# A change to a kernel

A Trainium2 kernel in raw Bass. Each change is traced through the code before it is run; then its result is given, and at the end why.

## The inputs

From the reference program:

~~~python
D_MODEL = 1024
BATCH = 1
SEQ = 256
DEPTH = 1
HEAD_DIM = 64
N_NSA_HEADS = 8
N_NSA_KV = 2
NSA_REP = N_NSA_HEADS // N_NSA_KV
N_FOX_HEADS = 4
N_SB_HEADS = 4
D_NSA = N_NSA_HEADS * HEAD_DIM
D_FOX = N_FOX_HEADS * HEAD_DIM
D_SB = N_SB_HEADS * HEAD_DIM
D_MIX = D_NSA + D_FOX + D_SB
N_NSA_BRANCH = 3
CMP_LEN = 32
CMP_STRIDE = 16
CMP_HIDDEN = 128
SEL_LEN = 64
SEL_TOPK = 16
WINDOW = 512
Q_BLOCK = 128
N_EXPERTS = 32
TOP_K = 4
D_EXPERT = D_MODEL
SWIGLU_LIMIT = 7.0
SWIGLU_ALPHA = 1.702
MOE_BLOCK = 256
DEEPNORM_ALPHA = (2 * DEPTH) ** 0.25
DEEPNORM_BETA = (8 * DEPTH) ** -0.25
LN_EPS = 1e-5
RMS_EPS = 1e-6
NEG_INF = -1e30
FORGET_BIAS_INIT = 3.0
COL_NSA_Q = D_NSA
COL_NSA_KV = N_NSA_BRANCH * 2 * N_NSA_KV * HEAD_DIM
COL_NSA_GATE = N_NSA_BRANCH * N_NSA_HEADS
COL_FOX_QKV = 3 * D_FOX
COL_FOX_F = N_FOX_HEADS
COL_SB_QKV = 3 * D_SB
OFF_NSA_KV = COL_NSA_Q
OFF_NSA_GATE = OFF_NSA_KV + COL_NSA_KV
OFF_FOX_QKV = OFF_NSA_GATE + COL_NSA_GATE
F32 = jnp.float32
~~~

The reference program's inputs, by name, type and shape:

~~~text
x: float32 [1, 256, 1024]
w_in: float32 [1, 1024, 2844]
b_in: float32 [1, 2844]
cmp_pos_k: float32 [1, 32, 64]
cmp_pos_v: float32 [1, 32, 64]
cmp_w1_k: float32 [1, 2048, 128]
cmp_w2_k: float32 [1, 128, 64]
cmp_w1_v: float32 [1, 2048, 128]
cmp_w2_v: float32 [1, 128, 64]
g_out: float32 [1, 1024]
w_out: float32 [1, 1024, 1024]
ln1_g: float32 [1, 1024]
ln1_b: float32 [1, 1024]
router_w: float32 [1, 1024, 32]
router_b: float32 [1, 32]
w_gate_up: float32 [1, 32, 1024, 2048]
b_gate_up: float32 [1, 32, 2048]
w_down: float32 [1, 32, 1024, 1024]
b_down: float32 [1, 32, 1024]
ln2_g: float32 [1, 1024]
ln2_b: float32 [1, 1024]
~~~

## The kernel

This version passes the check below. Parts that the changes do not touch are left out, as marked.

~~~python
from contextlib import ExitStack
import concourse.bass as bass
from concourse import mybir
ALU = mybir.AluOpType
ACT = mybir.ActivationFunctionType
AX = mybir.AxisListType
F32 = mybir.dt.float32
BF16 = mybir.dt.bfloat16
U32 = mybir.dt.uint32
I32 = mybir.dt.int32
P = 128
TOKENS = 256
TB = TOKENS // P
D = 1024
KT = D // P
DH = 64
CMP_LEN, CMP_STRIDE, CMP_BLOCKS = 32, 16, 16
N_EXPERTS = 32
TOP_K = 4
PAIRS = N_EXPERTS // 2
IN_ORDER = 3
SLOTS = 64
XSLOTS = 32
MAX_EXTRA = (TOKENS - SLOTS) // XSLOTS
EXPERTS_PADDED = N_EXPERTS + 2
GU_CHUNKS = 4
DN_CHUNKS = 4
assert KT == 2 * GU_CHUNKS == 2 * DN_CHUNKS
ALPHA = 2.0 ** 0.25
SCALE = DH ** -0.5
LN_EPS, RMS_EPS = 1e-5, 1e-6
LIMIT, SWIGLU_ALPHA = 7.0, 1.702
MASKED = -1e30
NOT_ROUTED = -4096.0
N_ROWS, G_OUT_COL = 57, 49
GELU_C = 0.7978845608028654
C_Q, C_KC, C_VC, C_KS, C_VS, C_KW, C_VW, C_GATE = 0, 512, 640, 768, 896, 1024, 1152, 1280
C_FQ, C_FK, C_FV, C_FF, C_BQ, C_BK, C_BV, D_IN = 1304, 1560, 1816, 2072, 2076, 2332, 2588, 2844
V_SEL, V_WIN, V_GATE, V_FOX, V_F, V_SB, V_COLS = 0, 128, 256, 280, 536, 540, 796
W_IN_GROUPS = [(C_KC, C_KS), (C_KS, C_FQ), (0, C_KC), (C_FQ, C_FV), (C_FV, C_BQ), (C_BQ, C_BV), (C_BV, D_IN)]
def slope(head):
    return 2.0 ** (-8.0 * (head + 1) / 8)
def hybrid_layer(nc, x, w_in, b_in, pos_k, pos_v, w1_k, w2_k, w1_v, w2_v, g_out, w_out, ln1_g, ln1_b,
                 router_w, router_b, w_gu, b_gu, w_dn, b_dn, ln2_g, ln2_b, out):
    with ExitStack() as ctx:
        def sb(name, cols, dt=F32):
            return ctx.enter_context(nc.sbuf_tensor(name, [P, cols], dt))
        def sem(name):
            return ctx.enter_context(nc.semaphore(name))
        GU = KT * 2 * D
        WB = sb("WB", 2 * GU + KT * D)
        reg_b, reg_a, reg_dn = WB[:, 0:GU], WB[:, GU:2 * GU], WB[:, 2 * GU:2 * GU + KT * D]
        gu_slot = [reg_a.rearrange("p (k n) -> p k n", k=KT), reg_b.rearrange("p (k n) -> p k n", k=KT)]
        dn_slot = reg_dn.rearrange("p (k n) -> p k n", k=KT)
        def dn_rows(e, k, n, last=False):
            if e == 1 and k < 2:
                return dn_odd[:, k:k + n, :]
            return (dn_last if last else dn_slot)[:, k:k + n, :]
# ... lines 59 to 67 left out
        def w_cols(grp, k, c, n):
            a = W_IN_GROUPS[grp][0]
            return w_in_g[grp][:, k, c - a:c - a + n]
        wo_sb = dn_slot
        def carver(region):
            at = [0]
            def take(cols, **shape):
                a = region[:, at[0]:at[0] + cols]
                at[0] += cols
                if shape:
                    names = " ".join(shape)
                    a = a.rearrange(f"p ({names}) -> p {names}", **shape)
                return a
            return take
        X = sb("X", TB * D)
# ... lines 83 to 86 left out
        bgu = S1[:, KT * TOKENS:KT * TOKENS + 512]
        S2 = sb("S2", 6400)
# ... lines 89 to 114 left out
        CT = take(TB * P, b=TB, t=P)
        oh = take(TB * P, b=TB, s=P)
        sel = take(2 * SLOTS, e=2, s=SLOTS)
# ... lines 118 to 122 left out
        K = sb("K", 1142)
# ... lines 124 to 126 left out
        pidx = take(4)
# ... lines 128 to 141 left out
        ecnt = take(2)
        row1 = take(16)
        before = take(2 * P)
# ... lines 145 to 149 left out
        QUARTER = GU // GU_CHUNKS
# ... lines 151 to 163 left out
        V = take(TB * V_COLS, b=TB, c=V_COLS)
# ... lines 165 to 168 left out
        L = [take(768) for _ in range(3)]
        PT = [take(768) for _ in range(2)]
# ... lines 171 to 176 left out
        VCZ = take(512, h=8, d=DH)
# ... lines 178 to 197 left out
        def first_keys(a):
            return a.rearrange("p (h c) -> p h c", h=2)[:, :, 0:256]
        def last_keys(a):
            return a.rearrange("p (h c) -> p h c", h=2)[:, :, 256:384]
# ... lines 202 to 220 left out
        PB = [ctx.enter_context(nc.psum_tensor(f"PB{i}", [P, 512], F32)) for i in range(8)]
# ... lines 222 to 230 left out
        s_gul = [[sem(f"s_gul{e}{c}") for c in range(GU_CHUNKS)] for e in range(2)]
# ... lines 232 to 242 left out
        NL = len(outputs) - 2
# ... lines 244 to 257 left out
        NU = len(units)
        NSA = 8
# ... lines 260 to 266 left out
        def need(eng, what):
            n, v = ready[what]
            eng.wait_ge(s[n], v)
        def chain(eng, name):
            n = [0]
            def link(ins):
                n[0] += 1
                ins.then_inc(s[name], 1)
                eng.wait_ge(s[name], n[0])
            return link
        @block.sync
        def _(sp_):
# ... lines 279 to 281 left out
            for i, (a, b) in enumerate(W_IN_GROUPS):
# ... lines 283 to 286 left out
                if i == 1:
                    for c, n, at, _ in toks.values():
                        sp.dma_start(bV[:, at:at + n], b_in[0:1, c:c + n].broadcast_to([P, n])).then_inc(s["bv_ld"], 16)
            gu_v = w_gu[0].rearrange("e (h p m) n -> e p h m n", p=P, h=2)
            dn_v = w_dn[0].rearrange("e (h p m) n -> e p h m n", p=P, h=2)
            def load_gu(i, par, c):
                kk = KT // GU_CHUNKS
                src = gu_v[2 * i + par] if isinstance(i, int) else gu_v[bass.ds(2 * i + par, 1)].rearrange("e p h m n -> (e p) h m n")
                sp.dma_start(gu_slot[par][:, kk * c:kk * c + kk, :], src[:, c // 2, 2 * (c % 2):2 * (c % 2) + 2, :]).then_inc(s_gul[par][c], 16)
            def load_dn(i, par, c):
                kk = KT // DN_CHUNKS
                src = dn_v[2 * i + par] if isinstance(i, int) else dn_v[bass.ds(2 * i + par, 1)].rearrange("e p h m n -> (e p) h m n")
                sp.dma_start(dn_rows(par, kk * c, kk, isinstance(i, int) and 2 * i + par == N_EXPERTS - 1), src[:, c // 2, 2 * (c % 2):2 * (c % 2) + 2, :]).then_inc(s_dnl[par][c], 16)
            def count_extra_blocks(e):
                n = sp.value_load(nx[0:1, e:e + 1] if isinstance(e, int) else nx[0:1, bass.ds(e, 1)], min_val=0, max_val=MAX_EXTRA)
                sp.reg_add(xcount, xcount, n)
            def use_by_extra_blocks(c):
                return sp.snap(sp.snap(xcount, min_val=0, max_val=96) * 4 + (c + 1), min_val=1, max_val=4 * 97)
# ... lines 305 to 316 left out
            for t, src in ((lng, ln1_g), (lnb, ln1_b)):
                sp.dma_start(t, src[0:1, :].broadcast_to([P, D])).then_inc(s["ln_ld"], 16)
            sp.dma_start(rw.rearrange("p (h m) e -> p h m e", h=2),
                         router_w[0].rearrange("(h p m) e -> p h m e", p=P, h=2)).then_inc(s["ln_ld"], 16)
# ... lines 321 to 336 left out
            load_dn(0, 1, 0)
            def next_gu(i, par, chunks=range(GU_CHUNKS)):
                for c in chunks:
                    xc = use_by_extra_blocks(c)
                    sp.wait_ge(s["guc"], i * (2 * GU_CHUNKS) + (par * GU_CHUNKS + c + 1))
                    sp.wait_ge(s["xguc"], xc)
                    load_gu(i + 1, par, c)
            def next_dn(i, par, chunks=range(1, DN_CHUNKS)):
                for c in chunks:
                    xc = use_by_extra_blocks(c)
                    sp.wait_ge(s["dn_used"], i * (2 * DN_CHUNKS) + (par * DN_CHUNKS + c + 1))
                    sp.wait_ge(s["xdnc"], xc)
                    if c == 0:
                        load_dn(i + 1, par, c)
                    else:
                        load_dn(i + par, 1 - par, c)
# ... lines 353 to 374 left out
            count_extra_blocks(N_EXPERTS - 2)
            sp.wait_ge(s["guc"], (N_EXPERTS - 1) * GU_CHUNKS)
            sp.wait_ge(s["xguc"], use_by_extra_blocks(GU_CHUNKS - 1))
            for c in range(1, DN_CHUNKS):
                load_dn(PAIRS - 1, 1, c)
            for t, src in ((fg, ln2_g), (fb, ln2_b)):
                sp.dma_start(t, src[0:1, :].broadcast_to([P, D])).then_inc(s["ln2_ld"], 16)
            for b in range(TB):
                for h in range(2):
# ... lines 384 to 453 left out
            def reciprocal_deviation(n):
                pool.wait_ge(s["lnstat"], n + 1)
                o = 24 + 4 * (n % 2)
                pool.tensor_tensor(st[:, o + 2:o + 3], st[:, o + 1:o + 2], half[:, 0:1], ALU.pow).then_inc(s["lnp"], 1)
# ... lines 458 to 462 left out
        def _(act):
# ... lines 464 to 478 left out
            for n in range(4):
                act.dma_start(bgu[32 * n:32 * n + N_EXPERTS, :], b_gu[0][:, 512 * n:512 * n + 512]).then_inc(s["bgu_ld"], 16)
            for b in (1, 3):
                act.wait_ge(s["xt_ps"], b + 1)
# ... lines 483 to 486 left out
            def bias_copy(dst, src, name, p0, p1):
                return act.activation(dst, src, ACT.Identity, bias=cols[p0:p1, bcol[name]:bcol[name] + 1])
# ... lines 489 to 513 left out
            def exps(u):
                act.wait_ge(s["ttr"], u + 1)
                l = L[u % 3]
                for c, (a, b) in enumerate(((0, 128), (128, 256), (256, 512), (512, 768))):
                    ins = act.activation(l[:, a:b], l[:, a:b], ACT.Exp, bias=nmx[u % 3][:, c:c + 1],
                                         accum_out=sm[u % 3][:, c:c + 1])
                ins.then_inc(s["exp"], 1)
            def pta(u):
                act.wait_ge(s["pts"], 2 * u + 1)
                if u >= 2:
                    act.wait_ge(s["pv"], u - 1)
                act.activation(PT[u % 2][:, 0:384], PB[4][:, 0:384], ACT.Copy).then_inc(s["pta"], 1)
            def squares(i):
                kind, r = o_order[i]
                last = {"nsa": 2 * r + 2, "fox": 9 + r, "sb": NU + 1 + r}[kind]
                act.wait_ge(s["pv"], last)
                ps = PB[6 + i % 2][:, 0:256]
                g = {"nsa": 0, "fox": 1, "sb": 2}[kind]
                first = r == 0
                if not first:
                    act.wait_ge(s["ssq_acc"], sum(1 for k, rr_ in o_order[:i] if rr_ > 0))
                link(act.activation(ssq[:, g, :] if first else sq, ps, ACT.Square))
                act.activation(oT[:, i, :], ps, ACT.Copy, scale=cols[:, G_OUT_COL + i:G_OUT_COL + i + 1]).then_inc(s["oscaled"], 1)
# ... lines 537 to 590 left out
            def slots_to_sbuf(h, bank, n):
                act.wait_ge(s["ga"], n)
                act.activation(xg[:, 4 * h:4 * h + 4, :].rearrange("p k s -> p (k s)"), PB[bank][:, :], ACT.Copy)\
                   .then_inc(s["xg_ok"], 1)
# ... lines 595 to 598 left out
            def extra_slots():
                act.reg_add(xcount, xcount, 1)
                xc = act.snap(xcount, min_val=1, max_val=96)
                act.wait_ge(s["xga"], xc)
                act.activation(xrows, PB[7][:, 0:256], ACT.Copy).then_inc(s["xgs"], 1)
                act.wait_ge(s["xgt"], xc)
                act.activation(yx[:, 0:KT * XSLOTS], PB[7][:, 256:512], ACT.Copy).then_inc(s["xxg"], 1)
            def extra_sigmoid():
                act.wait_ge(s["xgok"], act.snap(xcount, min_val=1, max_val=96))
                act.activation(act_x[0:64, :], gt[0:64, :], ACT.Gelu_apprx_sigmoid).then_inc(s["xsig"], 1)
            def extra_act_copy():
                xc = act.snap(xcount, min_val=1, max_val=96)
                act.wait_ge(s["xct"], xc)
                act.activation(CTx[:, :, :].rearrange("p b t -> p (b t)"), PB[7][:, 0:256], ACT.Copy)\
                   .then_inc(s["xctd"], 1)
                act.wait_ge(s["xat"], xc)
                act.activation(actTx[:, :, :].rearrange("p c s -> p (c s)"), PB[6][:, 0:256], ACT.Copy)\
                   .then_inc(s["xactT"], 1)
            def extra_outputs():
                act.wait_ge(s["xdnc"], act.snap(act.snap(xcount, min_val=0, max_val=96) * 4 + DN_CHUNKS, min_val=1, max_val=4 * 97))
                act.activation(yx, PB[6][:, :], ACT.Copy).then_inc(s["xyd"], 1)
            def sigmoid(n):
                act.wait_ge(s["g_ok"], n)
                act.activation(act_sb, gt, ACT.Gelu_apprx_sigmoid).then_inc(s["sig"], 1)
            def act_columns(bank, n):
                act.wait_ge(s["at"], n)
                act.activation(actT[:, :, :].rearrange("p c s -> p (c s)"), PB[bank][:, :], ACT.Copy)\
                   .then_inc(s["actT"], 1)
            def combine_weights(n):
                act.wait_ge(s["ct"], n)
                act.wait_ge(s["comb"], n)
                act.activation(CT[:, :, :].rearrange("p b t -> p (b t)"), PB[6][:, 0:256], ACT.Copy)\
                   .then_inc(s["ct_sb"], 1)
            def expert_output(e, n, bank=7):
                act.wait_ge(s["dn_used"], n * DN_CHUNKS)
                act.activation(ysb[64 * e:64 * e + 64, 1, :], PB[bank][64:128, :], ACT.Copy).then_inc(s["ysb_ok"], 1)
            def extra_blocks(t):
                n = act.value_load(nx[0:1, t:t + 1] if isinstance(t, int) else nx[0:1, bass.ds(t, 1)], min_val=0,
                                   max_val=MAX_EXTRA)
                with act.If(n > 0):
                    with act.Fori(0, n):
                        extra_slots()
                        extra_sigmoid()
                        extra_act_copy()
                        extra_outputs()
                act.nop()
# ... lines 645 to 670 left out
        def _(pe):
            mm_, tr = pe.matmul, pe.transpose
            def every_fourth(a, m):
                return a.rearrange("p (q m) -> p m q", m=4)[:, m, :]
            def mm(o, l, r, start, stop):
                return mm_(o, l, r, start=start, stop=stop, skip_group_check=True)
# ... lines 677 to 688 left out
            pe.wait_ge(s["xt_sb"], 4)
            def stay_busy(bank, n):
                for _ in range(n):
                    mm(bank[:, 0:2 * P], ident, before, True, True)
# ... lines 693 to 761 left out
            def transposes(u):
                pe.wait_ge(s["scaled"], u + 1)
                l = L[u % 3]
                for h in range(2):
                    if u >= 1:
                        pe.wait_ge(s["pta" if h == 0 else "ptb"], u)
                    elif h == 0:
                        pe.wait_ge(s["pct_sb"], 1)
# ... lines 770 to 797 left out
            def gate_sums():
                pe.wait_ge(s["logf"], 1)
                pe.wait_ge(s["tables"], 11)
                pe.wait_ge(s["ttr"], NSA)
                mm(PB[3][:, 0:4], le_ones[:, 0:P], lf[:, 0, :], True, True)
                mm(PB[3][:, 4:8], le_ones[:, P:256], lf[:, 0, :], False, False)
                mm(PB[3][:, 4:8], le_ones[:, 0:P], lf[:, 1, :], False, True).then_inc(s["clq"], 1)
            def gate_rows():
                pe.wait_ge(s["clq_sb"], 1)
                pe.wait_ge(s["logf"], 3)
                for h in range(4):
                    ps = PB[2 + h // 2][:, 256 * (h % 2):256 * (h % 2) + 256]
                    mm(ps, lfb[:, 0, h, :], le_ones, h % 2 == 0, False)
                    ins = mm(ps[:, P:256], lfb[:, 1, h, :], le_ones[:, 0:P], False, True)
                ins.then_inc(s["fb_ps"], 1)
# ... lines 813 to 830 left out
            def sb_scores(j):
                for b in range(TB):
                    for h in range(2):
                        d = slice(DH * h, DH * h + DH)
                        ins = mm(PB[h][:, 256 * b:256 + P * b], bk[d, j, P * b:P * b + P], bq[d, j, P * b:256], b == 0, True)
                ins.then_inc(s["zs"], 1)
            def sb_sums(j):
                pe.wait_ge(s["spm"], j + 1)
                v0 = PB[2 * j + 1][:, :].rearrange("p (h t) -> p h t", h=2)
                v1 = PB[2 * j][:, 0:256].rearrange("p (h t) -> p h t", h=2)
                mm(v0, neg_ge, first_keys(sp[j]), True, False)
                mm(v0[:, :, P:256], le_ones[:, P:256], last_keys(sp[j]), False, True)
                mm(v1, neg_ge, last_keys(sp[j]), True, True).then_inc(s["incl"], 1)
            def sb_values(j):
                i = 6 + j
                pe.wait_ge(s["oscaled"], i - 1)
                pe.wait_ge(s["aexp"], j + 1)
                for h in range(2):
                    c = V_SB + P * j + DH * h
                    o = PB[6 + i % 2][64 * h:64 * h + 64, :]
                    mm(o[:, 0:256], V[:, 0, c:c + DH], zm[j][:, 384 * h:384 * h + 256], True, False)
                    ins = mm(o[:, P:256], V[:, 1, c:c + DH], zm[j][:, 384 * h + 256:384 * h + 384], False, True)
                ins.then_inc(s["pv"], 1)
            def group_squares(g):
                pe.wait_ge(s["ssq_acc"], (3, 4, 5)[g])
                if g > 0:
                    pe.wait_ge(s["rms_in"], g)
                for b in range(TB):
                    mm(PB[0][:, 2 * g + b:2 * g + b + 1], ssq[:, g, P * b:P * b + P], ones1, g == 0 and b == 0,
                       True).then_inc(s["ssqm"], 1)
# ... lines 861 to 912 left out
            for b in range(TB):
                if b == 1:
                    stay_busy(PB[3], 5)
                for h in range(2):
                    pe.wait_ge(s["x1ok"], 2 * b + h + 1)
                    if b == 1 and h == 0:
                        pe.wait_ge(s["ymix"], 12)
                    for k in range(4):
# ... lines 921 to 925 left out
                if b == 0:
                    pe.wait_ge(s["ymix"], 11)
                stay_busy(PB[3], 1)
                for k in range(KT):
                    if k % 4 == 0:
                        pe.wait_ge(s["x1tsb"], 2 * b + k // 4 + 1)
                    q = 32 * (k % 4)
                    ins = mm(PB[b][q:q + 32, 0:P], rw[:, k, :], x1T[:, k, P * b:P * b + P], k < 4, k >= 4)
                ins.then_inc(s["lgp"], 1)
                pe.wait_ge(s["lgc"], b + 1)
                mm(PB[b][:, 256:256 + N_EXPERTS], lgT[:, b, :], fold, True, True).then_inc(s["lgt"], 1)
            pe.wait_ge(s["route"], 1)
            mm(PB[2][:, 0:32], before[:, 0:P], msk[:, 0, :], True, False)
            mm(PB[2][:, 32:64], before[:, P:256], msk[:, 0, :], False, False)
            mm(PB[2][:, 64:96], before[:, P:256], msk[:, 0, :], False, False)
            stay_busy(PB[3], 2)
            pe.wait_ge(s["route"], 2)
            mm(PB[2][:, 32:64], before[:, 0:P], msk[:, 1, :], False, False)
            mm(PB[2][:, 64:96], before[:, P:256], msk[:, 1, :], False, True).then_inc(s["cntp"], 1)
            stay_busy(PB[3], 2)
            acc = lambda b, h: PB[2 * b + h]
            def gather(h, bank, parts=range(4)):
                for k in parts:
                    for b in range(TB):
                        ins = mm(PB[bank][:, P * k:P * k + P], x_sb[:, b, P * (4 * h + k):P * (4 * h + k) + P],
                                 oh[:, b, :], k == 0 and b == 0, b == TB - 1)
                if k == 3:
                    ins.then_inc(s["ga"], 1)
            def combine(parts=range(4)):
                for n in parts:
                    b, h = n // 2, n % 2
                    ins = mm(acc(b, h)[:, :], CT[:, b, :], ysb[:, h, :], False, False)
                if n == 3:
                    ins.then_inc(s["comb"], 1)
            def gate_up_chunk(c, e):
                for k in range(2 * c, 2 * c + 2):
                    for n in range(4):
                        ins = mm(PB[4 + n // 2][64 * (n % 2):64 * (n % 2) + 64, :], xg[:, k, 64 * e:64 * e + 64],
                                 gu_slot[e][:, k, 512 * n:512 * n + 512], k == 0, False)
                return ins
            def extra_gate_up_chunk(c, e):
                for k in range(2 * c, 2 * c + 2):
                    for n in range(4):
                        ins = mm(PB[6][32 * n:32 * n + 32, :], xgx[:, k % 2, k // 2, :],
                                 gu_slot[e][:, k, 512 * n:512 * n + 512], k == 0, False)
                return ins
            def gate_up_bias(e):
                for n in range(4):
                    ins = mm(PB[4 + n // 2][64 * (n % 2):64 * (n % 2) + 64, :], sel[32 * n:32 * n + 32, e, :],
                             bgu[32 * n:32 * n + 32, :], False, True)
                return ins
            def extra_gate_up_bias(e):
                for n in range(4):
                    ins = mm(PB[6][32 * n:32 * n + 32, :], sel[32 * n:32 * n + 32, e, 0:XSLOTS],
                             bgu[32 * n:32 * n + 32, :], False, True)
                return ins
            def gate_up(e, loaded, n):
                for c in range(GU_CHUNKS):
                    pe.wait_ge(s_gul[e][c], 16 * loaded)
                    gate_up_chunk(c, e).then_inc(s["guc"], 1)
                pe.wait_ge(s["oht"], n)
                gate_up_bias(e).then_inc(s["gu"], 1)
            def down_chunk(c, e, last=False):
                rows_ = actT_last if last else actT
                bank = PB[4 if last else 7]
                for k in range(2 * c, 2 * c + 2):
                    for h in range(2):
                        ins = mm(bank[64 * h:64 * h + 64, :], rows_[:, k % 4, 64 * (k // 4):64 * (k // 4) + 64],
                                 dn_rows(e, k, 1, last)[:, 0, 512 * h:512 * h + 512], k == 0, k == KT - 1)
                return ins
            def extra_down_chunk(c, e, last):
                for k in range(2 * c, 2 * c + 2):
                    for h in range(2):
                        r = 64 * h + 32 * (k % 2)
                        ins = mm(PB[6][r:r + 32, :], actTx[:, k % 4, 32 * (k // 4):32 * (k // 4) + 32],
                                 dn_rows(e, k, 1, last)[:, 0, 512 * h:512 * h + 512], k < 2, k >= KT - 2)
                return ins
            def down(e, loaded, n, between=None):
                last = isinstance(n, int) and n == N_EXPERTS
                pe.wait_ge(s["actT"], n)
                if not last:
                    pe.wait_ge(s["ysb_ok"], n)
                    pe.wait_ge(s["ysb_dv"], n)
                for c in range(DN_CHUNKS):
                    pe.wait_ge(s_dnl[e][c], 16 * loaded)
                    down_chunk(c, e, last).then_inc(s["dn_used"], 1)
                    if between is not None:
                        between(c)
            def act_transposes(n):
                pe.wait_ge(s["act"], n)
                for c in range(4):
                    ins = tr(PB[5][:, P * c:P * c + P], every_fourth(act_sb, c), ident)
                ins.then_inc(s["at"], 1)
            def weight_transposes():
                for b in range(TB):
                    ins = tr(PB[6][:, P * b:P * b + P], ohw[:, b, :], ident)
                ins.then_inc(s["ct"], 1)
            pe.wait_ge(s["ohs"], 1)
            gather(0, 6)
            gather(1, 7)
            def expert_weight_transposes():
                pe.wait_ge(s["wts_ok"], 1)
                for r in range(4):
                    ins = mm(PB[1][32 * r:32 * r + 32, 0:P], lg[:, r // 2, :], ident, True, True)
                ins.then_inc(s["wt_ps"], 1)
            def expert_biases():
                pe.wait_ge(s["nx_ok"], 1)
                for r in range(4):
                    b, h = r // 2, r % 2
                    ins = mm(acc(b, h)[:, :], CT[32 * r:32 * r + 32, 0, :], ysb[32 * r:32 * r + 32, h, :], True, False)
                ins.then_inc(s["comb"], 1)
            xcount = pe.alloc_register("pe_extra_blocks")
            pe.reg_mov(xcount, 0)
            def extra_gather():
                pe.reg_add(xcount, xcount, 1)
                xc = pe.snap(xcount, min_val=1, max_val=96)
                pe.wait_ge(s["xoh"], xc)
                for b in range(TB):
                    for q in range(4):
                        ins = mm(PB[7][32 * q:32 * q + 32, 0:256], ohx[:, b, :], x_sb[:, b, 256 * q:256 * q + 256],
                                 b == 0, b == TB - 1)
                ins.then_inc(s["xga"], 1)
                pe.wait_ge(s["xgs"], xc)
# ... lines 1049 to 1052 left out
            def extra_act_transposes():
                xc = pe.snap(xcount, min_val=1, max_val=96)
                pe.wait_ge(s["xact"], pe.snap(xc + 1, min_val=2, max_val=97))
                for b in range(TB):
                    ins = tr(PB[7][:, P * b:P * b + P], ohwx[:, b, :], ident)
                ins.then_inc(s["xct"], 1)
                for c in range(4):
                    ins = tr(PB[6][:, 64 * c:64 * c + 64], every_fourth(act_x[0:64, :], c), ident[0:64, 0:64])
                ins.then_inc(s["xat"], 1)
            def extra_combine():
                xc = pe.snap(xcount, min_val=1, max_val=96)
                pe.wait_ge(s["xyd"], xc)
                for b in range(TB):
                    for h in range(2):
                        mm(acc(b, h)[:, :], CTx[64 * h:64 * h + 64, b, :], yx[64 * h:64 * h + 64, :], False, False)
            def extra_blocks(e, loaded, t, slots_copied, weights_copied, outputs_copied):
                count = pe.value_load(nx[0:1, t:t + 1] if isinstance(t, int) else nx[0:1, bass.ds(t, 1)], min_val=0,
                                      max_val=MAX_EXTRA)
                with pe.If(count > 0):
                    with pe.Fori(0, count):
                        pe.wait_ge(s["ysb_ok"], outputs_copied + 1)
                        pe.wait_ge(s["ysb_dv"], outputs_copied + 1)
                        pe.wait_ge(s["ct_sb"], weights_copied)
                        pe.wait_ge(s["xg_ok"], slots_copied)
                        extra_gather()
                        for c in range(GU_CHUNKS):
                            extra_gate_up_chunk(c, e).then_inc(s["xguc"], 1)
                        extra_gate_up_bias(e).then_inc(s["xgu"], 1)
                        extra_act_transposes()
                        xc = pe.snap(xcount, min_val=1, max_val=96)
                        pe.wait_ge(s["xctd"], xc)
                        pe.wait_ge(s["xactT"], xc)
                        for c in range(DN_CHUNKS):
                            pe.wait_ge(s_dnl[e][c], 16 * loaded)
                            extra_down_chunk(c, e, isinstance(t, int) and t == N_EXPERTS - 1).then_inc(s["xdnc"], 1)
                        extra_combine()
                pe.nop()
            expert_weight_transposes()
            pe.wait_ge(s["xg_ok"], 2)
            pe.wait_ge(s["bgu_ld"], 64)
            gate_up(0, 1, 1)
            pe.wait_ge(s["ysb_ok"], 1)
            pe.wait_ge(s["bdn_ld"], 64)
            expert_biases()
            extra_blocks(0, 1, 0, 2, 0, 0)
            weight_transposes()
            act_transposes(1)
            with pe.Fori(0, PAIRS - 1) as i:
                down(0, i + 1, 2 * i + 1)
                gate_up(1, i + 1, 2 * i + 2)
                pe.wait_ge(s["ct_sb"], i + 1)
                extra_blocks(1, i + 1, 2 * i + 1, 2 * i + 2, i + 1, 2 * i + 1)
                act_transposes(2 * i + 2)
                pe.wait_ge(s["ohs"], i + 2)
                gather(0, 6, range(2))
                def gather_rest(c):
                    if c == 1:
                        gather(0, 6, range(2, 4))
                    if c == 2:
                        gather(1, 4)
                down(1, i + 1, 2 * i + 2, gather_rest)
                pe.wait_ge(s["xg_ok"], 2 * i + 4)
                gate_up(0, i + 2, 2 * i + 3)
                pe.wait_ge(s["ysb_ok"], 2 * i + 3)
                pe.wait_ge(s["ysb_dv"], 2 * i + 3)
# ... lines 1118 to 1122 left out
            pe.wait_ge(s["actT"], N_EXPERTS - 1)
            gate_up(1, PAIRS, N_EXPERTS)
            def last_transposes(c):
                if c == 1:
                    act_transposes(N_EXPERTS)
# ... lines 1128 to 1133 left out
            for b in range(TB):
                for h in range(2):
                    mm(acc(b, h)[:, :], CT[:, b, :], ysb[:, h, :], False, True).then_inc(s["comb"], 1)
        @block.vector
        def _(dve):
            link = chain(dve, "v_self")
            ts, tt, stt, cp = dve.tensor_scalar, dve.tensor_tensor, dve.scalar_tensor_tensor, dve.tensor_copy
            dve.wait_ge(s["tables"], 3)
            dve.wait_ge(s["cst"], 1)
# ... lines 1143 to 1155 left out
            def evict(n):
# ... lines 1157 to 1163 left out
                if base in toks:
                    c, w, at, _ = toks[base]
                    ins = tt(V[:, int(name[-1]), at:at + w], ps[:, 0:w], bV[:, at:at + w], ALU.add)
                elif base[0] == "q":
                    ins = ts(qn[:, int(base[1]), :], ps[:, 0:256], bias(0, P), SCALE, ALU.add, ALU.mult)
# ... lines 1169 to 1184 left out
            dve.wait_ge(s["ev_dve"], ready["vw.1"][1])
            ts(gs, V[:, :, V_GATE:V_GATE + 24], -80.0, None, ALU.max).then_inc(s["g_in"], 1)
            dve.wait_ge(s["hid"], 1)
            cp(hx, PB[4][:, 0:P]).then_inc(s["hid"], 1)
# ... lines 1189 to 1213 left out
            tt(VCZ, PB[7][:, 0:DH].unsqueeze(1).broadcast_to([P, 8, DH]),
               vmask.unsqueeze(2).broadcast_to([P, 8, DH]), ALU.mult).then_inc(s["kcv_sb"], 1)
            evict(10)
            dve.wait_ge(s["csc"], 3)
            link(tt(Lc, PB[4][:, 256:512], cb.rearrange("p b h n -> p (b h n)"), ALU.add))
            Lc3 = Lc.rearrange("p (h n) -> p h n", n=16)
            link(dve.tensor_reduce(cmx, Lc3, AX.X, ALU.max))
            tt(Lc3, Lc3, cmx.unsqueeze(2).broadcast_to([P, 16, 16]), ALU.subtract).then_inc(s["cexp_in"], 1)
            evict(11)
            def compressed_probabilities():
                dve.wait_ge(s["cexp"], 1)
                link(dve.tensor_reduce(csm, Lc3, AX.X, ALU.add))
                link(dve.reciprocal(csm, csm))
                for b in range(TB):
                    c3 = csm[:, 8 * b:8 * b + 8].rearrange("p (r g) -> p r g", g=2)
                    ins = stt(c3, c3, avail[:, b:b + 1], gs[:, b, 0:8].rearrange("p (g r) -> p r g", g=2), ALU.mult,
                              ALU.mult)
                link(ins)
                tt(Lc3, Lc3, csm.unsqueeze(2).broadcast_to([P, 16, 16]), ALU.mult).then_inc(s["pc"], 1)
            def ttr(u):
                kind, r = units[u]
# ... lines 1235 to 1245 left out
                link(ins)
                ts(nmx[u % 3], m, -1.0, None, ALU.mult).then_inc(s["ttr"], 1)
            def scale(u):
                kind, r = units[u]
# ... lines 1250 to 1260 left out
            def ptb(u):
                dve.wait_ge(s["pts"], 2 * u + 2)
                if u >= 2:
                    dve.wait_ge(s["pv"], u - 1)
                cp(PT[u % 2][:, 384:768], PB[5][:, 0:384]).then_inc(s["ptb"], 1)
            def add_square(i):
                kind, r = o_order[i]
                if r > 0:
                    dve.wait_ge(s["oscaled"], i + 1)
                    a = ssq[:, {"nsa": 0, "fox": 1, "sb": 2}[kind], :]
                    tt(a, a, sq, ALU.add).then_inc(s["ssq_acc"], 1)
                    dve.wait_ge(s["ssq_acc"], sum(1 for _, q in o_order[:i + 1] if q > 0))
            for t in range(NSA + 3):
# ... lines 1274 to 1285 left out
                if t == 7:
# ... lines 1287 to 1289 left out
                    for b in range(TB):
                        cp(lfb[:, b, :, :], lf[:, b, :].unsqueeze(2).broadcast_to([P, 4, P])).then_inc(s["logf"], 1)
                if t == NSA + 1:
                    dve.wait_ge(s["clq"], 1)
# ... lines 1294 to 1303 left out
            def copy_sb_scores(j):
                dve.wait_ge(s["zs"], j + 1)
                cp(zc[j][:, 0:384], PB[0][:, 0:384])
                cp(zc[j][:, 384:768], PB[1][:, 0:384]).then_inc(s["zcp"], 1)
            def softplus(j):
                dve.wait_ge(s["sps"], j + 1)
                dve.wait_ge(s["zmk"], j + 1)
                link(stt(sp[j], zc[j], 0.0, sp[j], ALU.max, ALU.add))
                tt(sp[j], sp[j], strict_01, ALU.mult).then_inc(s["spm"], 1)
            def sb_exponent(j):
                dve.wait_ge(s["incl"], j + 1)
                tt(last_keys(zm[j]), last_keys(zm[j]), PB[2 * j][:, 0:256].rearrange("p (h t) -> p h t", h=2), ALU.add)
                tt(first_keys(zm[j]), first_keys(zm[j]), PB[2 * j + 1][:, :].rearrange("p (h t) -> p h t", h=2), ALU.add)\
                    .then_inc(s["arg"], 1)
# ... lines 1318 to 1332 left out
            def mean_square(g):
                dve.wait_ge(s["ssqm"], 2 * g + 2)
                ts(rms[:, 2 * g:2 * g + 2], PB[0][:, 2 * g:2 * g + 2], 1.0 / (512, 256, 256)[g], RMS_EPS, ALU.mult,
                   ALU.add).then_inc(s["rms_in"], 1)
            def add_mixed(n):
                g, b, h = op_order[n]
                dve.wait_ge(s["op"], n + 1)
                dve.wait_ge(s["rms_p"], g + 1)
                if n > 0:
                    dve.wait_ge(s["ymix"], n)
                yh = y[:, b, 512 * h:512 * h + 512]
                stt(yh, PB[op_bank[n]][:, :], rms[:, 2 * g + b:2 * g + b + 1], yh, ALU.mult, ALU.add)\
                    .then_inc(s["ymix"], 1)
# ... lines 1346 to 1357 left out
            def half_stats(v, b, h):
                return dve.bn_stats(st[:, 12 * b + 6 * h:12 * b + 6 * h + 6], v[:, b, 512 * h:512 * h + 512])
            def by_rows(a):
                return a.rearrange("p (m q) -> p q m", q=P)
            def in_order(a):
                return a.rearrange("p (q m) -> p q m", q=P)
            def norm(v, b, n, g, bt, dst, loaded, place=lambda a: a, view=lambda a: a):
                o = 24 + 4 * b
                link(dve.bn_aggr(st[:, o:o + 2], st[:, 12 * b:12 * b + 12]))
                ts(st[:, o + 1:o + 2], st[:, o + 1:o + 2], LN_EPS, None, ALU.add).then_inc(s["lnstat"], 1)
                dve.wait_ge(s[loaded], 48 if loaded == "ln_ld" else 32)
                for h in range(2):
                    c = slice(512 * h, 512 * h + 512)
# ... lines 1371 to 1386 left out
            def route(b):
                dve.wait_ge(s["lgt"], b + 1)
                link(tt(lg[:, b, :], PB[b][:, 256:256 + N_EXPERTS], rb, ALU.add))
                link(dve.max(m8[:, b, :], lg[:, b, :]))
                link(dve.max_index(idx8[:, 8 * b:8 * b + 8], m8[:, b, :], lg[:, b, :]))
                link(cp(idx4f[:, 4 * b:4 * b + 4], idx8[:, 8 * b:8 * b + 4]))
                link(tt(oh4[:, b, :, :], iota_s[:, 0:N_EXPERTS].unsqueeze(2).broadcast_to([P, N_EXPERTS, 4]),
                        idx4f[:, 4 * b:4 * b + 4].unsqueeze(1).broadcast_to([P, N_EXPERTS, 4]), ALU.is_equal))
                dve.tensor_reduce(msk[:, b, :], oh4[:, b, :, :], AX.X, ALU.add).then_inc(s["route"], 1)
                ts(lg[:, b, :], lg[:, b, :], m8[:, b, 0:1], None, ALU.subtract).then_inc(s["ract"], 1)
            dve.wait_ge(s["x1ok"], 2 * TB)
            route(0)
            dve.memset(posm[:, N_EXPERTS:, :], NOT_ROUTED)
            dve.memset(wts[:, N_EXPERTS:, :], 0.0)
            dve.memset(ecnt[:, 0:1], 0.0).then_inc(s["ysb_dv"], 1)
            link(dve.memset(ecnt[:, 1:2], 1.0))
            route(1)
            dve.wait_ge(s["cntp"], 1)
            dve.wait_ge(s["route"], 2)
            pm = posm[:, 0:N_EXPERTS, :].rearrange("p e b -> p b e")
            link(stt(pm, PB[2][:, 0:2 * N_EXPERTS].rearrange("p (b e) -> p b e", b=TB), -NOT_ROUTED, msk, ALU.add, ALU.mult))
            ts(pm, pm, NOT_ROUTED, None, ALU.add).then_inc(s["routed"], 1)
            dve.wait_ge(s["routed"], 1)
            tt(oh.rearrange("p b (e s) -> p b e s", e=2), iota_s.unsqueeze(1).unsqueeze(1).broadcast_to([P, TB, 2, SLOTS]),
               posm[:, 0:2, :].rearrange("p e b -> p b e").unsqueeze(3).broadcast_to([P, TB, 2, SLOTS]), ALU.is_equal)\
                .then_inc(s["ohs"], 1)
            count = PB[2][:, 64:96]
            n_sum = [oh4[:, 0, 8 * j:8 * j + 8, :].rearrange("p e k -> p (e k)") for j in range(2)]
            link(ts(n_sum[0], count, float(SLOTS), None, ALU.is_gt))
            for j in range(1, MAX_EXTRA):
                dst = nx[:, 0:N_EXPERTS] if j == MAX_EXTRA - 1 else n_sum[j % 2]
                ins = stt(dst, count, float(SLOTS + XSLOTS * j), n_sum[(j - 1) % 2], ALU.is_gt, ALU.add)
                if j < MAX_EXTRA - 1:
                    link(ins)
            ins.then_inc(s["nx_ok"], 1)
            for b in range(TB):
# ... lines 1423 to 1425 left out
                link(dve.reciprocal(row1[:, b:b + 1], row1[:, b:b + 1]))
                link(ts(lg[:, b, :], lg[:, b, :], row1[:, b:b + 1], None, ALU.mult))
                ins = cp(wts[:, 0:N_EXPERTS, b], lg[:, b, :])
                if b == 0:
                    link(ins)
            ins.then_inc(s["wts_ok"], 1)
            dve.wait_ge(s["wts_ok"], 1)
            def one_hots(step):
                ins = None
                for e in range(2):
                    for b in range(TB):
                        pc, wc = curp[:, 2 * e + b:2 * e + b + 1], curw[:, 2 * e + b:2 * e + b + 1]
                        ts(oh[:, b, 64 * e:64 * e + 64], iota_s, pc, None, ALU.is_equal)
                        ins = ts(ohw[:, b, 64 * e:64 * e + 64], iota_s, pc, wc, ALU.is_equal, ALU.mult)
                ins.then_inc(s["ohs"], 1)
            def expert_rows(e):
                ts(sel[:, e, :], pidx[:, 0:1].broadcast_to([P, SLOTS]), ecnt[:, e:e + 1], None, ALU.is_equal).then_inc(s["oht"], 1)
            def next_expert_rows(e, n):
                ts(ecnt[:, e:e + 1], ecnt[:, e:e + 1], 2.0, None, ALU.add).then_inc(s["cse"], 1)
                dve.wait_ge(s["cse"], n)
                expert_rows(e)
            for e in range(2):
                for b in range(TB):
                    ins = ts(ohw[:, b, 64 * e:64 * e + 64], iota_s, posm[:, e, b:b + 1], wts[:, e, b:b + 1],
                             ALU.is_equal, ALU.mult)
            ins.then_inc(s["xact"], 1)
            expert_rows(0)
            expert_rows(1)
            def activations(gate, up, rows, a, g_ok, clip, sig, done, count):
                g, u, a = gt[0:rows, :], ut[0:rows, :], a[0:rows, :]
                ts(g, gate, LIMIT, None, ALU.min).then_inc(s[g_ok], 1)
                ts(u, up, LIMIT, -LIMIT, ALU.min, ALU.max).then_inc(s[clip], 1)
                dve.wait_ge(s[clip], count)
                dve.wait_ge(s[sig], count)
                stt(a, u, 1.0, a, ALU.add, ALU.mult).then_inc(s[done], 1)
            xcount = dve.alloc_register("dve_extra_blocks")
            dve.reg_mov(xcount, 0)
            xexperts = dve.alloc_register("dve_experts_with_extra_blocks")
            dve.reg_mov(xexperts, 0)
            def extra_one_hots():
# ... lines 1466 to 1469 left out
                dve.wait_ge(s["xdnc"], earlier)
                ts(curx, curx, -float(XSLOTS), None, ALU.add).then_inc(s["xcur"], 1)
                dve.wait_ge(s["xcur"], xc)
                for b in range(TB):
                    ts(ohx[:, b, :], iota_s[:, 0:XSLOTS], curx[:, b:b + 1], None, ALU.is_equal)
                    for q in range(4):
                        ins = ts(ohwx[:, b, 32 * q:32 * q + 32], iota_s[:, 0:XSLOTS], curx[:, b:b + 1], xw[:, b:b + 1],
                                 ALU.is_equal, ALU.mult)
                ins.then_inc(s["xoh"], 1)
            def extra_activations(E1):
                xc = dve.snap(xcount, min_val=1, max_val=96)
                dve.wait_ge(s["act"], E1)
                dve.wait_ge(s["xact"], xc)
                dve.wait_ge(s["xgu"], xc)
                activations(PB[6][0:64, :], PB[6][64:128, :], 2 * XSLOTS, act_x, "xgok", "xclip", "xsig", "xact", xc)
            def expert_activations(n):
                dve.wait_ge(s["gu"], n)
                activations(PB[4][:, :], PB[5][:, :], P, act_sb, "g_ok", "clip", "sig", "act", n)
            def expert_output(e, n, bank=7):
                dve.wait_ge(s["dn_used"], n * DN_CHUNKS)
                cp(ysb[64 * e:64 * e + 64, 0, :], PB[bank][0:64, :]).then_inc(s["ysb_dv"], 1)
            def extra_count(t):
                return dve.value_load(nx[0:1, t:t + 1] if isinstance(t, int) else nx[0:1, bass.ds(t, 1)], min_val=0,
                                      max_val=MAX_EXTRA)
            def first_extra_slots(t):
                at = (lambda a: a[:, t:t + 1, :]) if isinstance(t, int) else (lambda a: a[:, bass.ds(t, 1), :])
                n = extra_count(t)
                with dve.If(n > 0):
                    ts(curx, at(posm).rearrange("p e b -> p (e b)"), -float(SLOTS - XSLOTS), None, ALU.add)
                    cp(xw, at(wts).rearrange("p e b -> p (e b)")).then_inc(s["xin"], 1)
                    dve.reg_add(xexperts, xexperts, 1)
                    extra_one_hots()
                dve.nop()
            def extra_blocks(t, activations_done):
                n = extra_count(t)
                with dve.If(n > 0):
                    extra_activations(activations_done)
                dve.nop()
                with dve.If(n > 1):
                    with dve.Fori(1, n):
                        extra_one_hots()
                        extra_activations(activations_done)
                dve.nop()
            def next_one_hots(i):
                cp(curp, posm[:, 2:4, :].rearrange("p e b -> p (e b)") if isinstance(i, int) else
                   posm[:, bass.ds(2 * i + 2, 2), :].rearrange("p e b -> p (e b)"))
                cp(curw, wts[:, 2:4, :].rearrange("p e b -> p (e b)") if isinstance(i, int) else
                   wts[:, bass.ds(2 * i + 2, 2), :].rearrange("p e b -> p (e b)")).then_inc(s["cur"], 1)
                dve.wait_ge(s["cur"], i + 1)
                dve.wait_ge(s["ct"], i + 1)
                dve.wait_ge(s["ga"], 2 * i + 2)
                one_hots(1)
# ... lines 1522 to 1549 left out
            for b in range(TB):
# ... lines 1551 to 1555 left out
                link(dve.bn_aggr(st[:, o:o + 2], st[:, 12 * b:12 * b + 12]))
                ts(st[:, o + 1:o + 2], st[:, o + 1:o + 2], LN_EPS, None, ALU.add).then_inc(s["lnstat"], 1)
            dve.wait_ge(s["ln2_ld"], 32)
            for b in range(TB):
# ... lines 1560 to 1569 left out
_INS = ['x', 'w_in', 'b_in', 'cmp_pos_k', 'cmp_pos_v', 'cmp_w1_k', 'cmp_w2_k', 'cmp_w1_v', 'cmp_w2_v', 'g_out', 'w_out',
        'ln1_g', 'ln1_b', 'router_w', 'router_b', 'w_gate_up', 'b_gate_up', 'w_down', 'b_down', 'ln2_g', 'ln2_b']
_OUTS = [((1, 256, 1024), 'float32')]
def kernel(**inputs):
# ... lines 1574 to 1579 left out
    for name in _INS:
        a = _np.ascontiguousarray(inputs[name])
        arrays[f"in_{name}_dram"] = a
        args.append(nc.dram_tensor(f"in_{name}_dram", a.shape, _mybir.dt.from_np(a.dtype), kind="ExternalInput").ap())
    for i, (shape, dtype) in enumerate(_OUTS):
        dt = _mybir.dt.from_np(_np.dtype(dtype))
        args.append(nc.dram_tensor(f"out_{i}_dram", shape, dt, kind="ExternalOutput").ap())
# ... lines 1587 to 1590 left out
~~~

## The check

Each version is built for the chip and then run in the instruction-level simulator with its race detector on. The run must end, and the outputs must be finite and agree with the reference within bounds. A version can fail by a data race, a semaphore race, a deadlock, NaN or inf, wrong values, a read of memory that it has not written, or a refusal by the build. The simulator fills memory that was never written with NaN and refuses most reads of bytes that still belong to an earlier tile. The race detector takes semaphore waits and drains, with what follows from them, as order. Queue order serves between TensorE's matmuls and transposes, except in the row-tile case below; on another engine it does not order a compute instruction's write after an earlier compute instruction's read, whatever the distance. It also counts as data races, when nothing orders them, two engines on one PSUM bank and 32-partition quadrant, reads included; two matmuls from different row tiles of one tiling mode into one bank and quadrant; and two Pool instructions in which different Q7 cores both read or both write the same 16 partitions, the cores being counted from each operand's start partition. A wait on an engine's compute instruction covers its earlier compute instructions. Most reads of SBUF or PSUM bytes last written under another tensor's name are refused, padding included.

## Change 1, to the kernel above

~~~diff
--- before.py
+++ after.py
@@ -942,7 +942,6 @@
             pe.wait_ge(s["route"], 2)
             mm(PB[2][:, 32:64], before[:, 0:P], msk[:, 1, :], False, False)
             mm(PB[2][:, 64:96], before[:, P:256], msk[:, 1, :], False, True).then_inc(s["cntp"], 1)
-            stay_busy(PB[3], 2)
             acc = lambda b, h: PB[2 * b + h]
             def gather(h, bank, parts=range(4)):
                 for k in parts:
@@ -957,11 +956,11 @@
                     ins = mm(acc(b, h)[:, :], CT[:, b, :], ysb[:, h, :], False, False)
                 if n == 3:
                     ins.then_inc(s["comb"], 1)
-            def gate_up_chunk(c, e):
+            def gate_up_chunk(c, e, biased=False):
                 for k in range(2 * c, 2 * c + 2):
                     for n in range(4):
                         ins = mm(PB[4 + n // 2][64 * (n % 2):64 * (n % 2) + 64, :], xg[:, k, 64 * e:64 * e + 64],
-                                 gu_slot[e][:, k, 512 * n:512 * n + 512], k == 0, False)
+                                 gu_slot[e][:, k, 512 * n:512 * n + 512], k == 0 and not biased, biased and k == KT - 1)
                 return ins
             def extra_gate_up_chunk(c, e):
                 for k in range(2 * c, 2 * c + 2):
@@ -969,10 +968,10 @@
                         ins = mm(PB[6][32 * n:32 * n + 32, :], xgx[:, k % 2, k // 2, :],
                                  gu_slot[e][:, k, 512 * n:512 * n + 512], k == 0, False)
                 return ins
-            def gate_up_bias(e):
+            def gate_up_bias(e, first=False):
                 for n in range(4):
                     ins = mm(PB[4 + n // 2][64 * (n % 2):64 * (n % 2) + 64, :], sel[32 * n:32 * n + 32, e, :],
-                             bgu[32 * n:32 * n + 32, :], False, True)
+                             bgu[32 * n:32 * n + 32, :], first, not first)
                 return ins
             def extra_gate_up_bias(e):
                 for n in range(4):
@@ -1020,6 +1019,9 @@
                 for b in range(TB):
                     ins = tr(PB[6][:, P * b:P * b + P], ohw[:, b, :], ident)
                 ins.then_inc(s["ct"], 1)
+            pe.wait_ge(s["bgu_ld"], 64)
+            pe.wait_ge(s["oht"], 1)
+            gate_up_bias(0, True)
             pe.wait_ge(s["ohs"], 1)
             gather(0, 6)
             gather(1, 7)
@@ -1033,6 +1035,8 @@
                 for r in range(4):
                     b, h = r // 2, r % 2
                     ins = mm(acc(b, h)[:, :], CT[32 * r:32 * r + 32, 0, :], ysb[32 * r:32 * r + 32, h, :], True, False)
+                    if r == 0:
+                        ins.then_inc(s["gu"], 1)
                 ins.then_inc(s["comb"], 1)
             xcount = pe.alloc_register("pe_extra_blocks")
             pe.reg_mov(xcount, 0)
@@ -1089,12 +1093,14 @@
                 pe.nop()
             expert_weight_transposes()
             pe.wait_ge(s["xg_ok"], 2)
-            pe.wait_ge(s["bgu_ld"], 64)
-            gate_up(0, 1, 1)
+            for c in range(GU_CHUNKS):
+                pe.wait_ge(s_gul[0][c], 16)
+                gate_up_chunk(c, 0, True).then_inc(s["guc"], 1)
             pe.wait_ge(s["ysb_ok"], 1)
             pe.wait_ge(s["bdn_ld"], 64)
             expert_biases()
             extra_blocks(0, 1, 0, 2, 0, 0)
+            pe.wait_ge(s["xact"], 1)
             weight_transposes()
             act_transposes(1)
             with pe.Fori(0, PAIRS - 1) as i:
@@ -1401,6 +1407,9 @@
             dve.memset(ecnt[:, 0:1], 0.0).then_inc(s["ysb_dv"], 1)
             link(dve.memset(ecnt[:, 1:2], 1.0))
             route(1)
+            def expert_rows(e):
+                ts(sel[:, e, :], pidx[:, 0:1].broadcast_to([P, SLOTS]), ecnt[:, e:e + 1], None, ALU.is_equal).then_inc(s["oht"], 1)
+            expert_rows(0)
             dve.wait_ge(s["cntp"], 1)
             dve.wait_ge(s["route"], 2)
             pm = posm[:, 0:N_EXPERTS, :].rearrange("p e b -> p b e")
@@ -1438,8 +1447,6 @@
                         ts(oh[:, b, 64 * e:64 * e + 64], iota_s, pc, None, ALU.is_equal)
                         ins = ts(ohw[:, b, 64 * e:64 * e + 64], iota_s, pc, wc, ALU.is_equal, ALU.mult)
                 ins.then_inc(s["ohs"], 1)
-            def expert_rows(e):
-                ts(sel[:, e, :], pidx[:, 0:1].broadcast_to([P, SLOTS]), ecnt[:, e:e + 1], None, ALU.is_equal).then_inc(s["oht"], 1)
             def next_expert_rows(e, n):
                 ts(ecnt[:, e:e + 1], ecnt[:, e:e + 1], 2.0, None, ALU.add).then_inc(s["cse"], 1)
                 dve.wait_ge(s["cse"], n)
@@ -1449,7 +1456,6 @@
                     ins = ts(ohw[:, b, 64 * e:64 * e + 64], iota_s, posm[:, e, b:b + 1], wts[:, e, b:b + 1],
                              ALU.is_equal, ALU.mult)
             ins.then_inc(s["xact"], 1)
-            expert_rows(0)
             expert_rows(1)
             def activations(gate, up, rows, a, g_ok, clip, sig, done, count):
                 g, u, a = gt[0:rows, :], ut[0:rows, :], a[0:rows, :]
@@ -1483,7 +1489,10 @@
                 dve.wait_ge(s["xgu"], xc)
                 activations(PB[6][0:64, :], PB[6][64:128, :], 2 * XSLOTS, act_x, "xgok", "xclip", "xsig", "xact", xc)
             def expert_activations(n):
-                dve.wait_ge(s["gu"], n)
+                if isinstance(n, int) and n == 1:
+                    dve.wait_ge(s["guc"], GU_CHUNKS)
+                else:
+                    dve.wait_ge(s["gu"], n)
                 activations(PB[4][:, :], PB[5][:, :], P, act_sb, "g_ok", "clip", "sig", "act", n)
             def expert_output(e, n, bank=7):
                 dve.wait_ge(s["dn_used"], n * DN_CHUNKS)
~~~

### Trace

1. The hunks in order.
- PE: one `stay_busy(PB[3], 2)` is removed after `cntp`.
- `gate_up_chunk` gains `biased`: start becomes `k == 0 and not biased`, stop becomes `biased and k == KT - 1`. Banks 4 and 5.
- `gate_up_bias` gains `first`, giving start=`first`, stop=`not first`.
- PE: waits on `bgu_ld` 64 and `oht` 1, then `gate_up_bias(0, True)`, all ahead of the `ohs` wait.
- `expert_biases`: the r == 0 matmul increments `gu`.
- The first `gate_up(0, 1, 1)` is opened into four waits on `s_gul[0][c]` 16, each with a chunk incrementing `guc`. A wait on `xact` 1 now precedes `weight_transposes()`.
- DVE: `expert_rows` and the call for e = 0 move up behind `route(1)`. The old definition and call go, and `expert_rows(1)` stays.
- DVE: `expert_activations(1)` waits on `guc` 4 instead of `gu` 1.

2. The removed `stay_busy` carries no wait or increment. The count matmuls write PB[2], and the dummy ones wrote PB[3], which `expert_biases` later starts afresh with start=True at r = 3. Nothing reads the dummy result.

3. Do the chunks accumulate on the bias correctly? The bias matmuls run with start=True: n = 0 on PB[4] partitions 0..63, n = 1 on PB[4] 64..127, n = 2 and 3 likewise on PB[5]. Each covers all 512 columns. The PSUM page of the Trainium skill says such a matmul clears the bits of its bank on the quadrants it writes, then sets them. The n = 0 and n = 1 outputs take different quadrants, so neither clears the other's bits. Chunk 0 has start False at k = 0 and adds, as do k = 1..7. At k = 7 stop is True. The sum is bias plus eight products, the same terms in another order, which is a rounding difference.

4. Does anything start a group in PB[4] or PB[5] between the bias and chunk 0? The PE sequence is `gather(0, 6)`, `gather(1, 7)`, `expert_weight_transposes` on PB[1], then the chunks. Banks 4 and 5 are left alone.

5. Are earlier readers of PB[4] and PB[5] finished when the bias writes, now earlier? The output-projection reads end at `ymix` 12, awaited by PE at b = 1, h = 0. The x1 transposes are partly unseen, but PE awaits `x1tsb` up to 2·1+1+1 = 4, their last copy, before the router matmuls of b = 1. Then the new `oht` 1 comes behind DVE's `route(1)`. The earlier attention uses of these banks feed the projection and lie behind those waits.

6. Row tiles: the bias matmuls use rows 32n..32n+31. Row tiles 0 and 1 share bank 4 but on separate quadrants; row tiles 2 and 3 do so in bank 5. The chunks use all 128 rows, so they are not row tiles of the same tiling mode, and queue order serves. Operands are SBUF to PSUM with equal start partitions, 32n for both `sel` and `bgu`. All legal.

7. Operands of the early bias. `bgu` comes from four DMAs issued by ACT at the start, each incrementing by 16, and the wait for 64 precedes the read. `sel[:, 0, :]` is written by `expert_rows(0)`, which increments `oht` to 1. That instruction reads `ecnt[:, 0:1]`, set by a memset; the following memset of `ecnt[:, 1:2]` is linked, so DVE waited on a later DVE instruction, covering the first. `pidx` belongs to the tables awaited long before.

8. Does the earlier write of `sel` land on live bytes? `sel` is a carve beside `CT` and `oh`, whose neighbourhood may have been scratch earlier. DVE reached it after `lgt` 2, so every PE instruction up to the router is complete. PE work still possible then is the count matmuls, reading `before` and `msk`; `before` is in the K carve. The place where `msk` is carved is left out. The earlier users behind `lgt` 2 are finished; an unseen alias cannot be judged.

9. Deadlock? PE increments `cntp` before waiting on `oht` 1. DVE raises `oht` before waiting on `cntp`. DVE's `route(1)` needs `lgt` 2, issued earlier by PE. ACT's bias DMAs do not follow any of this. No cycle appears.

10. Count of `oht`: e = 0 gives 1, `expert_rows(1)` gives 2, and later calls follow. `gate_up(1, ..., 2)` waits for 2, still behind `expert_rows(1)`. One engine makes all increments in order, so a wait has only one prefix that can satisfy it.

11. What did the old `oht` 1 wait cover on PE? It stood behind the `ohw` writes, the `wts` copies and the `nx` computation. `ohw` is read by `weight_transposes`: now covered by `xact` 1, whose increment is on the last of the four `ohw` writes. In an extra block DVE increments `xact` later, always after that first one, and `extra_act_transposes` asks for xc + 1, at least 2. `nx` is covered by `nx_ok` 1 within `expert_biases`, before `value_load`. PB[2]'s readers (the positions and the counts) precede the `nx_ok` increment, and PB[0]/PB[1] readers in `route` are earlier still. `lg` for the weight transposes has `wts_ok` 1.

12. `gu` count: r == 0 in `expert_biases` gives 1, `gate_up(1)` gives 2, so later waits keep their numbers. The r == 0 and r == 3 instructions are distinct, so each gets one increment. An unseen wait for `gu` 1 would be met somewhat later, still without needing the waiter's work from what is printed: `expert_biases` needs `ysb_ok`, `bdn_ld` and `nx_ok`, all before activations on DVE.

13. DVE's `guc` 4: is the PSUM complete? The increments come on the last matmul of each chunk; for c = 3 that is k = 7, n = 3. The TensorE page of the Trainium skill says matmuls complete in program order, so all of banks 4 and 5 are final. No bias follows. PE's next write to PB[5] is `act_transposes(1)` behind `act` 1, and to PB[4] in the loop's `gate_up(1)`, after `down(0)` awaited `actT` 1. No bank collision opens.

14. Overwriting `sel[:, 0, :]` by `next_expert_rows(0, ...)`: its call site is left out. The normal bias read now precedes `guc` 4, so a call behind `expert_activations(1)` stays ordered after it. The extra bias read keeps its old relations through `xgu`. Weight reloads on sync still follow `guc` and `xguc`, with unchanged counts 1..4 for the first expert.

15. Weighing. The riskiest new accesses are the early bias writes to PB[4] and PB[5], closed by `ymix` 12 and `x1tsb` 4, and the `ohw` read, closed by `pe.wait_ge(s["xact"], 1)`. The residual risk is an unseen alias of `sel` or an unseen wait. The forecast is a pass.

Verdict before the run: it passes the check (chance of passing: 88 in 100).

### Result

The version passed the check.

## Why change 1 passed

A near version failed with a data race:

~~~text
RaceCondition: Single-core race (core 0)
READ(S2) without proper synchronization with prior op WRITE(S2) which is DVE instruction #324, but this READ is only synchronized with DVE instructions through #323.
Prior Instruction I-3513 : DVE TensorScalarPtr wait:S[s_wts_ok]>=1 out=[dt.float32@S2_set+5440:[[6400, 128], [1, 64]]] in=[dt.float32@K_set+128:[[1142, 128], [1, 64]], dt.float32@K_set+196:[[1142, 128], [1, 1]], dt.float32@K_set+264:[[1142, 128], [1, 1]]] op0=AluOpType.is_equal reverse0=False op1=AluOpType.mult reverse1=False apply_transpose=False is_tensor_scalar_addr=False is_scalar_tensor_tensor=False is_tensor_tensor_scan=False negate_second_output=False 
[cut]
~~~

From that version to this one:

~~~diff
--- before.py
+++ after.py
@@ -1101,4 +1101,5 @@
             expert_biases()
             extra_blocks(0, 1, 0, 2, 0, 0)
+            pe.wait_ge(s["xact"], 1)
             weight_transposes()
             act_transposes(1)
~~~

The place most easily broken is the read of `ohw` in `weight_transposes()`. In the kernel before the change, `gate_up(0, 1, 1)` waited for `oht` 1. `expert_rows(0)` raised it after the four `ohw` writes, so that wait covered them too. Now `expert_rows(0)` runs right after `route(1)`, before those writes, and `oht` 1 says nothing about `ohw`. The new `pe.wait_ge(s["xact"], 1)` does: the increment sits on the last of the four writes. The checker counts a wait on an engine's compute instruction as covering that engine's earlier compute instructions.

The near version differs only by lacking that line. Its message names a DVE write with `is_equal` and `mult`, 64 columns in S2, waiting for `s_wts_ok`>=1. That is the first `ohw` write, #324. Order reached only #323, which fits the copy into `wts` that raises `wts_ok`, the latest DVE signal PE still awaited through `expert_weight_transposes()`. The reader is cut; it is likely the first transpose in `weight_transposes()`. `act_transposes(1)` waits for `act` 1, but comes after it.

The accumulation holds as well: the bias matmuls start banks 4 and 5 in separate quadrants, and the chunks add with start False. By the TensorE page of the Trainium skill, matmuls complete in program order, so `guc` 4 covers the sums.

On a chip. No chip run of this version is shown, and a pass in the simulator leaves that open.

The trace in hindsight. The forecast was right. Step 11 decided it: it asked what the old `oht` 1 wait had covered, found the `ohw` writes, and closed them with `xact` 1. The near version's message confirms that need.

Step 8 is false in a detail: "PE work still possible then is the count matmuls". After `lgt` 2 the printed code also issues `stay_busy(PB[3], 2)` between the count matmuls, reading `ident` and `before`. The pass leaves no conflict there. Step 5 is also loose: the wait for `x1tsb` 4 stands at k = 4, after the first four router matmuls of b = 1, not before all of them; it still comes before the early bias.

Recounted and right: `x1tsb` 4, `oht` 1 and 2, `guc` 4, `gu` 1 and 2, and xc + 1 at least 2. Steps 8, 12 and 14 rested partly on left-out lines: the carve around `sel`, unseen waits for `gu`, and the call of `next_expert_rows`. The pass settles these doubts for the checker.

To carry over. When a producer whose semaphore another engine awaits is moved earlier, list every write and every read that stood before its old increment, and find for each a wait that still follows it before the other engine's access to the same bytes or PSUM bank. Here the read of `ohw` depended on a semaphore raised by the write of `sel`.
